# A change to a kernel

A Trainium2 kernel in raw Bass. Each change is traced through the code before it is run; then its result is given, and at the end why.

## The inputs

From the reference program:

~~~python
D_MODEL = 1024
BATCH = 1
SEQ = 256
DEPTH = 2
GRID_W = 64
CTX_LEN = 256
N_MIXERS = 2
N_A_LAYERS = (DEPTH + 1) // 2
N_B_LAYERS = DEPTH // 2
D_FF = 2816
N_MOD = 9
EPS = 1e-6
ROPE_BASE = 10000.0
Q_BLOCK = 128
NEG_INF = -1e30
A_HEADS = 8
A_HEAD_DIM = 64
A_V_DIM = 2 * A_HEAD_DIM
A_QKV_COLS = 3 * A_HEADS * A_V_DIM
A_WIDTH = A_HEADS * A_V_DIM
B_Q_HEADS = 16
B_KV_HEADS = 4
B_HEAD_DIM = 64
B_GROUP = B_Q_HEADS // B_KV_HEADS
B_QKV_COLS = (B_Q_HEADS + 2 * B_KV_HEADS) * B_HEAD_DIM
B_WIDTH = B_Q_HEADS * B_HEAD_DIM
WINDOW = 128
BAND_BLOCK = 128
HEAD_DIM = 64
NORM_EPS = 1e-6
RWKV_HEADS = 8
RWKV_WIDTH = RWKV_HEADS * HEAD_DIM
RWKV_DECAY_RANK = 64
RWKV_ICLR_RANK = 64
RWKV_GATE_RANK = 128
RWKV_GN_EPS = 64e-5
NSA_Q_HEADS = 8
NSA_KV_GROUPS = 2
NSA_CMP_LEN = 32
NSA_CMP_STRIDE = 16
NSA_CMP_HIDDEN = 256
NSA_SEL_BLOCK = 64
NSA_SEL_TOPN = 16
NSA_WINDOW = 512
NSA_FORCE_SCORE = 1e9
SWA_Q_HEADS = 8
SWA_KV_HEADS = 2
SWA_WINDOW = 128
REL_BUCKETS = 32
PEER_HEADS = 8
def setup_inputs(seed=0):
    out = dict(first_inputs(seed))
    for name, value in second_inputs(seed + 1).items():
        if name != "x":
            out[name + "_2"] = value
    return out
def setup_inputs(seed=0):
    import zlib
    import numpy as np
    out = dict(_drawn_inputs(seed))
    spreads = {}
    factors = {'b_q_gain': 6.371,
     'b_k_gain': 6.087,
     'b_sink': 8.0,
     'ln2_w_2': 3.203,
     'lnf_w_2': 2.844,
     'rwkv_k_k_2': 4.841,
     'rwkv_ln_w_2': 4.67,
     'rwkv_ln_b_2': 4.17,
     'nsa_pe_k_2': 7.796,
     'swa_sinks_2': 7.122}
    for name, (base, spread) in spreads.items():
        noise = np.random.default_rng([zlib.crc32(name.encode()), seed]).standard_normal(out[name].shape)
        drawn = base * np.exp(spread * noise) if base else spread * noise
        out[name] = __import__('jax').numpy.asarray(drawn.astype(out[name].dtype))
    for name, factor in factors.items():
        out[name] = (out[name] * factor).astype(out[name].dtype)
    return out
~~~

## The kernel

This version passes the check below. Parts that the changes do not touch are left out, as marked.

~~~python
import math
from contextlib import ExitStack
import numpy as np
import concourse.bass as bass
from concourse import mybir
P = 128
F32 = mybir.dt.float32
F32R = mybir.dt.float32r
U32 = mybir.dt.uint32
I32 = mybir.dt.int32
ALU = mybir.AluOpType
ACT = mybir.ActivationFunctionType
AX = mybir.AxisListType.X
D = 1024
DC = D // P
LAT, CTX = 256, 256
TOK = LAT + CTX
# ... lines 18 to 21 left out
HD = 64
# ... lines 23 to 29 left out
RC = RW // P
CH = 64
GN_EPS = 64e-5
DECAY = -math.exp(-0.5)
N_CMP, CMP_LEN, CMP_STRIDE = 15, 32, 16
# ... lines 35 to 47 left out
IN = dict(rw=0, nq=1792, nkc=2304, nvc=2432, nks=2560, nvs=2688, nkw=2816, nvw=2944, ngate=3072,
# ... lines 49 to 51 left out
def weight_plan():
    plan = []
    def add(name, layer, row, col, width=1):
        if len(plan) % W_TILE + width > W_TILE:
            while len(plan) % W_TILE:
                plan.append(None)
        plan.append((name, layer, row, col, width))
        plan.extend(["+"] * (width - 1))
# ... lines 60 to 77 left out
    def square(name, layer, cols, rows=D, abreast=1):
        for k in range(rows // P):
            for c in cols[:abreast]:
                add(name, layer, k * P, c)
        for c in cols[abreast:]:
            for k in range(rows // P):
                add(name, layer, k * P, c)
    ffn("pre", 0)
    align()
    square("a_w_qkv", 0, range(0, 2 * D, P), abreast=2)
    for half in range(2):
        for k in range(DC):
            add("a_w_qkv", 0, k * P, 2 * D + half * 512, 4)
    align()
    square("a_w_o", 0, range(0, D, P), abreast=4)
# ... lines 93 to 95 left out
    square("b_w_qkv", 0, range(0, D + 256, P), abreast=2)
    for k in range(DC):
        add("b_w_qkv", 0, k * P, D + 256, 2)
    align()
    square("b_w_o", 0, range(0, D, P), abreast=4)
    ffn("post", 1)
    align()
    for l in range(2):
        for n in MIX_ORDER:
            square("w_in", l, [n * P])
# ... lines 106 to 120 stand in the diff
        align()
        for m in range(DC):
            for i, name in enumerate(("w_br_a", "w_br_b", "w_br_c")):
                if i:
                    square("w_in", l, [IN["gates"] + i * D + m * P])
                square(name, l, [m * P], RW)
        square("w_out", l, range(0, D, P))
        for i in range(2 * PEER_H):
            square("peer_wq", l, [i * P])
# ... lines 130 to 155 left out
CONST_AT, N_CONST = columns([
# ... lines 157 to 166 left out
def constants():
# ... lines 168 to 186 left out
    pos = np.stack([t // 64, t % 64]).astype(np.float32)
# ... lines 188 to 204 left out
    fold = np.zeros((4, 2, N_CMP + 1, 2, N_CMP), np.float32)
# ... lines 206 to 219 left out
    def __init__(self, sem, unit=1):
        self.sem, self.unit, self.seen = sem, unit, {}
    def due(self, eng, n=1):
        self.seen[id(eng)] = self.seen.get(id(eng), 0) + n
        return self.unit * self.seen[id(eng)]
class Ring:
    def __init__(self, full, free, bufs):
        self.full, self.free, self.bufs = full, free, bufs
        self.claimed, self.taken = 0, 0
    def given_back(self, n=1):
        return max(self.claimed + n - len(self.bufs), 0)
    def filled(self, n=1):
        return self.taken + n
    def coming(self):
        return self.bufs[self.claimed % len(self.bufs)]
    def claim(self):
        self.claimed += 1
        return self.bufs[(self.claimed - 1) % len(self.bufs)]
    def take(self):
        self.taken += 1
        return self.bufs[(self.taken - 1) % len(self.bufs)]
def model_kernel(nc, wstream, adastream, cond, vecs, consts, onehots, tokens, peer_uv, out):
    ctx = ExitStack()
    with ctx:
        def sem(name):
            return ctx.enter_context(nc.semaphore(name))
        def sb(name, shape, dt=F32):
            return ctx.enter_context(nc.sbuf_tensor(name, shape, dt))
        def signal(name, unit=1):
            return Signal(sem(name), unit)
        def ring(name, bufs):
            return Ring(sem(name + "_full"), sem(name + "_free"), bufs)
        xT = sb("xT", [P, DC, TOK])
        hT = sb("hT", [P, DC, TOK])
# ... lines 254 to 262 left out
        with ExitStack() as split:
            def part(name, *shape):
                return split.enter_context(nc.sbuf_tensor(name, [P, *shape], F32R))
# ... lines 266 to 276 left out
        ps = ctx.enter_context(nc.psum_tensor("ps", [P, 8, 512], F32))
        def const(name, i=0, w=None):
            at, width = CONST_AT[name]
            w = w or width
            return cst[:, at + i * w:at + (i + 1) * w]
        def v(name, i=0, w=1):
            at = VEC_AT[name][0] + i
            return vec[:, at:at + w]
# ... lines 285 to 318 left out
        D_ = ring("psd", [ps[:, i, :] for i in range(4)])
        A_ = ring("psa", [ps[:, 4 + i, :] for i in range(4)])
# ... lines 321 to 336 left out
        class Weights:
            def __init__(self, pe):
                self.pe, self.at, self.owed, self.tile = pe, 0, 0, None
            def next(self, *key, width=1):
                while PLAN[self.at] in (None, "+"):
                    self.at += 1
                assert PLAN[self.at] == (*key, width), (PLAN[self.at], key, width)
                tile, b = divmod(self.at, W_TILE)
                if self.tile != tile:
                    self.pe.wait_ge(w_full[tile % W_SLOTS], 16 * (tile // W_SLOTS + 1))
                    if self.tile is not None:
                        self.owed += 1
                    self.tile = tile
                self.at += 1
                return wt[:, tile % W_SLOTS, b * P:(b + width) * P]
# ... lines 352 to 356 left out
        def make_mm(pe, W):
            def mm(o, lhsT, rhs, start=True, stop=True, inc=None, **kw):
                ins = pe.matmul(o, lhsT, rhs, start=start, stop=stop, **kw)
                if inc is not None:
                    ins.then_inc(inc, 1)
                elif W.owed and not start:
                    ins.then_inc(w_free, 1)
                    W.owed -= 1
                return ins
            return mm
        def pe_project(pe, W, mm, name, l, cols, T, ring_of, src, parts_ready=False):
# ... lines 368 to 385 left out
        def dve_part(dve, step, k, T, sq=hT, total=None):
# ... lines 387 to 399 left out
        def pe_parts(pe, mm, T, idle=0):
# ... lines 401 to 420 left out
        def act_squares(act, step, T):
            load_ln_exp(act)
            for k in range(DC):
                act.activation(hT[:, k, 0:T], xT[:, k, 0:T], ACT.Square).then_inc(sq_ready.sem, 1)
# ... lines 425 to 436 left out
        def dve_residual(dve, step, m, l, which, T, last, nxt=None):
# ... lines 438 to 467 left out
        def groups_of(name, layer, cols, col=0):
# ... lines 469 to 473 left out
        class SplitHi:
# ... lines 475 to 478 left out
            def ahead(self):
                if self.left:
# ... lines 481 to 484 left out
                    self.act.activation(hi, raw_group(g), ACT.Copy).then_inc(w_hi_ready.sem, 1)
# ... lines 486 to 504 left out
        class SplitWeights:
            def __init__(self, pe, W):
                self.pe, self.W, self.group, self.owed = pe, W, None, 0
            def next(self, *key, width=1):
                W = self.W
                while PLAN[W.at] in (None, "+"):
                    W.at += 1
                assert PLAN[W.at] == (*key, width), (PLAN[W.at], key)
                group, b = divmod(W.at, GROUP)
                if self.group != group:
                    self.pe.wait_ge(split_ring.full, split_ring.filled())
                    self.bufs = split_ring.take()
                    if self.group is not None:
                        self.owed += 1
                    self.group = group
                W.at += 1
                return [w[:, b * P:(b + width) * P] for w in self.bufs]
            def mm(self, o, pairs, start, stop, inc):
                for i, (a, b) in enumerate(pairs):
                    ins = self.pe.matmul(o, a, b, start=start and i == 0, stop=stop and i == len(pairs) - 1)
                if inc is not None:
                    ins.then_inc(inc, 1)
                elif self.owed and not start:
                    ins.then_inc(split_ring.free, 1)
                    self.owed -= 1
# ... lines 530 to 539 left out
        def pe_by_chunk(pe, SW, columns, T, key, before=lambda k: None):
# ... lines 541 to 560 left out
        def pe_split_project(pe, SW, name, cols, T, r, abreast=0, before=lambda k: None):
# ... lines 562 to 616 left out
        def dve_xn(dve, k, T):
            dve.tensor_tensor(hT[:, k, 0:T], xT[:, k, 0:T], rstd[:, 0:T], ALU.mult).then_inc(xn_ready.sem, 1)
# ... lines 619 to 634 left out
        def act_first_norm(act, step, groups, T):
            act_squares(act, step, T)
            weights = SplitHi(act, groups, 0, BEGUN)
            for k in range(DC):
# ... lines 639 to 641 left out
                act.activation(h_hi[:, k, 0:T], hT[:, k, 0:T], ACT.Copy).then_inc(h_hi_ready.sem, 1)
# ... lines 643 to 657 left out
        def dve_split_norm(dve, step, groups, l, sub, T, abreast=False):
            weights = SplitLo(dve, step, groups, BEGUN, BEGUN)
            dve.wait_ge(rstd_ready.sem, rstd_ready.due(dve))
            for k in range(DC + 2):
                if k < DC:
                    if k == DC - 1:
                        dve_scaled(dve, step, k, T, l, sub)
                    dve.tensor_tensor(hT[:, k, 0:T], hT[:, k, 0:T], rstd[:, 0:T], ALU.mult).then_inc(xn_ready.sem, 1)
# ... lines 666 to 683 left out
        def pe_ffn(pe, W, mm, which, l, T, idle=0, first=False):
# ... lines 685 to 713 left out
        def act_ffn(act, step, which, l, sub, T, following, first=False):
# ... lines 715 to 727 left out
            def hidden(j):
                act.wait_ge(raw_ready.sem, raw_ready.due(act))
                act.activation(hid_hi[:, j, 0:T], hid_raw[:, 0:T], ACT.Copy).then_inc(hid_hi_ready.sem, 1)
# ... lines 731 to 749 left out
        def dve_ffn(dve, step, which, l, sub, T, following, ada=(), nxt=None, first=False):
# ... lines 751 to 793 left out
        def pe_heads(pe, SW, mm, name, cols):
            n = len(cols)
            for i in range(n + 2):
# ... lines 797 to 805 left out
                if i >= 2:
# ... lines 807 to 809 left out
                    mm(D_.claim()[:, 0:LAT], const("rot"), qn).then_inc(D_.full, 1)
        def act_heads(act, step, n, weights):
            for i in range(n + 1):
                if i < n:
# ... lines 814 to 818 left out
                    act.activation(raw, bank, ACT.Copy).then_inc(raw_ring.full, 1)
# ... lines 820 to 859 left out
        def pe_a_qkv(pe, W, mm):
            SW = SplitWeights(pe, W)
            pe_heads(pe, SW, mm, "a_w_qkv", range(0, 2 * D, P))
            for half in range(2):
                pe.wait_ge(D_.free, D_.given_back(4))
                banks = [D_.claim() for _ in range(4)]
# ... lines 866 to 876 left out
        def dve_a_qkv(dve, step):
# ... lines 878 to 881 left out
            for half in range(2):
                for _ in range(DC // 2):
                    weights.ahead()
                for t in range(4):
                    dve.wait_ge(D_.full, D_.filled())
                    bank = D_.take()
                    dve.tensor_copy(vA[:, t, half * 512:(half + 1) * 512], bank).then_inc(D_.free, 1)
# ... lines 889 to 917 left out
        SA, SB, SN = Attention("a"), Attention("b"), Attention("n")
        def keys_of(q):
            return (0, TOK) if q < QT else (LAT, TOK)
        def pe_a_attend(pe, W, mm):
            n = len(A_UNITS)
            for i in range(n + LAG + 1):
                if i < n:
# ... lines 925 to 929 left out
                    for c in range(2):
                        r = slice(c * HD, (c + 1) * HD)
                        mm(s[:, c, 0:k1 - k0], qT[r, h, q * P:(q + 1) * P], kT[r, h, k0:k1],
                           inc=SA.scored if c else None)
# ... lines 934 to 953 left out
        def act_a_attend(act):
            n = len(A_UNITS)
            for i in range(n + LAG):
                if i >= LAG:
# ... lines 958 to 961 left out
                    act.activation(turned[u % 4][:, 0:w // P, :],
                                   turn_banks[u % 2][:, 0:w].rearrange("p (a b) -> p a b", b=P),
                                   ACT.Copy).then_inc(SA.kept, 1)
# ... lines 965 to 1017 left out
        def act_a_out(act, step):
            load_ln_exp(act)
            weights = SplitHi(act, with_next(groups_of("a_w_o", 0, D), ffn_groups("post", 0)), ahead=1)
            for h in range(A_HEADS + 2):
# ... lines 1022 to 1034 left out
                if h >= 2:
                    act.wait_ge(raw_ready.sem, raw_ready.due(act))
                    act.activation(h_hi[:, h - 2, :], oT[:, h - 2, :], ACT.Copy).then_inc(h_hi_ready.sem, 1)
# ... lines 1038 to 1080 left out
        def pe_b_qkv(pe, W, mm):
# ... lines 1082 to 1084 left out
            banks = [D_.claim() for _ in range(4)]
# ... lines 1086 to 1092 left out
            for g in range(B_KV):
                pe.wait_ge(D_.free, D_.given_back())
                r = slice(g % 2 * HD, (g % 2 + 1) * HD)
                mm(D_.claim(), const("sel", g % 2, P)[r, :], kB[r, g // 2, :]).then_inc(D_.full, 1)
# ... lines 1097 to 1147 left out
        def act_b_attend(act):
            n = len(B_PAIRS)
            for i in range(n + LAG):
                if i >= LAG:
                    u = i - LAG
                    act.wait_ge(SB.turned, u + 1)
                    act.activation(b_turned[u % 3], ps[:, 4:6].rearrange("p x (a b) -> p x a b", b=P),
                                   ACT.Copy).then_inc(SB.kept, 1)
# ... lines 1156 to 1232 left out
        def copy_out(dve, dst, w):
            dve.wait_ge(D_.full, D_.filled())
            bank = D_.take()
            dve.tensor_copy(dst, bank[:, 0:w]).then_inc(D_.free, 1)
# ... lines 1237 to 1254 left out
        ROWS = [slice(i * CH, (i + 1) * CH) for i in range(2)]
# ... lines 1256 to 1260 left out
        mix_ready = signal("mix_ready")
        level_ready, turned_ready = signal("level_ready"), signal("turned_ready")
        act_ready = signal("act_ready")
        to_act = signal("to_act")
# ... lines 1265 to 1267 left out
        def pe_rwkv_in(pe, W, mm, l):
            def project(n):
                pe_project(pe, W, mm, "w_in", l, [n * P], LAT, lambda _: D_, hT, parts_ready=n == MIX_ORDER[0])
# ... lines 1271 to 1277 left out
            pe.wait_ge(act_ready.sem, act_ready.due(pe))
# ... lines 1279 to 1284 left out
            pe.wait_ge(mix_ready.sem, mix_ready.due(pe))
# ... lines 1286 to 1290 left out
            pe.wait_ge(mix_ready.sem, mix_ready.due(pe))
# ... lines 1292 to 1294 left out
        def act_rwkv_in(act, step, l):
            act.wait_ge(to_act.sem, to_act.due(act))
            step(act.activation(zs[0:64, 12, :], zs[0:64, 12, :], ACT.Tanh))
            step(act.activation(zs[:, 13, :], zs[:, 13, :], ACT.Sigmoid))
            act.sem_inc(act_ready.sem, 1)
            for m in range(RC):
                for dst, bias in ((ld, "w0"), (iclr, "a0")):
                    act.wait_ge(A_.full, A_.filled())
                    bank = A_.take()
                    act.activation(dst[:, m], bank[:, 0:LAT], ACT.Sigmoid, bias=v(bias, l * RC + m)).then_inc(A_.free, 1)
            for m in range(RC):
                act.wait_ge(A_.full, A_.filled())
                bank = A_.take()
                act.activation(gate[:, m], bank[:, 0:LAT], ACT.Copy).then_inc(A_.free, 1)
            act.drain().then_inc(to_dve.sem, 1)
            load_ln_exp(act)
            act.wait_ge(to_act.sem, to_act.due(act))
# ... lines 1312 to 1321 left out
            act.wait_ge(to_act.sem, to_act.due(act))
            act_rsqrt(act, step, lcum, lcum, 1.0, 0.0)
            act.sem_inc(to_dve.sem, 1)
        def dve_rwkv_in(dve, step, l):
# ... lines 1326 to 1341 left out
            dve.sem_inc(to_act.sem, 1)
# ... lines 1343 to 1346 left out
            dve.sem_inc(mix_ready.sem, 1)
# ... lines 1348 to 1353 left out
            dve.sem_inc(to_act.sem, 1)
# ... lines 1355 to 1361 left out
            dve.sem_inc(to_act.sem, 1)
# ... lines 1363 to 1366 left out
            dve.sem_inc(mix_ready.sem, 1)
# ... lines 1368 to 1382 left out
        def pe_rwkv_core(pe, W, mm, l):
            def gram(a, b, t):
                pe.wait_ge(D_.free, D_.given_back(2))
                banks = [D_.claim() for _ in range(2)]
                for u in range(4):
                    for c in range(2):
                        x = slice(t * P + c * CH, t * P + (c + 1) * CH)
                        for g, r in enumerate(ROWS):
                            mm(banks[g][ROWS[c], u * CH:(u + 1) * CH], a[r, u, x], b[r, u, x],
                               inc=D_.full if u == 3 and c else None)
# ... lines 1393 to 1409 left out
            def turn(t, g):
                pe.wait_ge(mix_ready.sem, mix_ready.due(pe))
# ... lines 1412 to 1414 left out
            for level in range(1, LEVELS):
# ... lines 1416 to 1422 left out
                for t, g in CHAINS:
                    pe.wait_ge(act_ready.sem, act_ready.due(pe))
# ... lines 1425 to 1428 left out
            for t in range(2):
                for g in range(2):
                    pe.wait_ge(mix_ready.sem, mix_ready.due(pe))
                    by_rows(A_, LAK[t][g], lambda u, c, r: vtok[r, t, (2 * u + g) * HD:(2 * u + g + 1) * HD])
                pe.wait_ge(A_.free, A_.given_back(2))
                banks = [A_.claim() for _ in range(2)]
                for u in range(4):
                    for g in range(2):
                        f = slice((2 * u + g) * HD, (2 * u + g + 1) * HD)
                        for c, r in enumerate(ROWS):
                            mm(banks[c][ROWS[g], u * CH:(u + 1) * CH], atok[r, t, f], XT[t][g][r, u, :],
                               inc=A_.full if u == 3 and g else None)
            for t, g in CHAINS:
                pe.wait_ge(act_ready.sem, act_ready.due(pe))
                by_rows(A_, XT[t][g], lambda u, c, r: W1[t][g][r, u, :])
        def act_rwkv_core(act, step, l):
            for dst in (vtok, atok, btok, ktok):
                for t in range(2):
                    act.wait_ge(A_.full, A_.filled())
                    bank = A_.take()
                    act.activation(dst[:, t], bank, ACT.Copy).then_inc(A_.free, 1)
# ... lines 1450 to 1464 left out
            for t in range(2):
                for g in range(2):
                    rows_out(W1[t][g], act_ready)
                for c in range(2):
                    act.wait_ge(A_.full, A_.filled())
                    bank = A_.take()
                    act.activation(xat[:, :, t, c * CH:(c + 1) * CH],
                                   bank[:, 0:4 * CH].rearrange("p (u j) -> p u j", j=CH), ACT.Copy).then_inc(A_.free, 1)
            for t, g in CHAINS:
                rows_out(by_group(utok, t)[:, :, g, :])
        def dve_rwkv_core(dve, step, l):
# ... lines 1476 to 1500 left out
            for t in range(2):
                for g in range(2):
# ... lines 1503 to 1505 left out
                    dve.sem_inc(mix_ready.sem, 1)
                    level_of(t, g, 1)
                    dve.sem_inc(level_ready.sem, 1)
            for level in range(1, LEVELS):
# ... lines 1510 to 1517 left out
                for t, g in CHAINS:
                    added(XT[t][g])
                    dve.sem_inc(mix_ready.sem, 1)
# ... lines 1521 to 1524 left out
        N_ = ring("nsa_p", [ps[:, 6], ps[:, 7]])
        NSA_COLS = [*range(IN["nq"], IN["nvs"], P), IN["nkw"]]
# ... lines 1527 to 1529 left out
        def pe_rwkv_out(pe, W, mm, l):
            place = [0, None]
            def project(steps):
                for _ in range(steps):
                    n, k = divmod(place[0], DC)
                    place[0] += 1
                    if k == 0:
                        pe.wait_ge(N_.free, N_.given_back())
                        place[1] = N_.claim()
                    mm(place[1][:, 0:LAT], W.next("w_in", l, k * P, NSA_COLS[n]), hT[:, k, 0:LAT], k == 0, k == DC - 1,
                       N_.full if k == DC - 1 else None)
            for c in range(LAT // CH):
                t, r = c // 2, ROWS[c % 2]
                if c:
                    pe.wait_ge(mix_ready.sem, mix_ready.due(pe))
                    pe.wait_ge(D_.free, D_.given_back(2))
                    banks = [D_.claim() for _ in range(2)]
                    for u in range(4):
                        for g, q in enumerate(ROWS):
                            mm(banks[g][r, u * HD:(u + 1) * HD], xat[q, u, t, r], state[c - 1][q, u, :],
                               inc=D_.full if u == 3 else None)
                    project(CHAIN_STEPS)
                if c < LAT // CH - 1:
                    if c:
                        pe.wait_ge(mix_ready.sem, mix_ready.due(pe))
# ... lines 1555 to 1563 left out
            pe.wait_ge(mix_ready.sem, mix_ready.due(pe))
            banks = y_banks_of[l] = []
            for m in range(RC):
                pe.wait_ge(D_.free, D_.given_back())
                bank = D_.claim()
                banks.append(bank)
                for t in range(2):
                    for i, (a, b) in enumerate(((vtok, lrk), (utok, lrb))):
                        for hh, q in enumerate(ROWS):
                            h = 2 * m + hh
                            mm(bank[q, t * P:(t + 1) * P], a[:, t, h * HD:(h + 1) * HD], b[:, t, h, :], i == 0, False)
                    for c in range(max(2 * t, 1), 2 * t + 2):
                        for hh, q in enumerate(ROWS):
# ... lines 1577 to 1579 left out
            project(4)
            for m in range(RC):
                pe.wait_ge(mix_ready.sem, mix_ready.due(pe))
                mm(banks[m][:, LAT:2 * LAT], const("centre"), y_[:, m], inc=centred.sem)
            project(6)
            for m in range(RC):
                pe.wait_ge(act_ready.sem, act_ready.due(pe))
                pe.wait_ge(gn_ring.free, gn_ring.given_back())
# ... lines 1588 to 1594 stand in the diff
        def dve_rwkv_out(dve, step, l):
            def projected(n):
                dve.wait_ge(N_.full, N_.filled())
                bank = N_.take()[:, 0:LAT]
                if n < RC:
                    dve.tensor_scalar(fN[:, n, :], bank, SCALE, None, ALU.mult).then_inc(N_.free, 1)
                else:
                    dve.tensor_copy(fN[:, n, :], bank).then_inc(N_.free, 1)
            for c in range(LAT // CH):
                t, r = c // 2, ROWS[c % 2]
                if c:
                    for g in range(2):
# ... lines 1607 to 1609 left out
                        step(dve.tensor_tensor(o, o, bank[r, 0:256].rearrange("p (u f) -> p u f", f=HD), ALU.add))
                        dve.sem_inc(D_.free, 1)
                    dve.sem_inc(mix_ready.sem, 1)
                if c < LAT // CH - 1:
# ... lines 1614 to 1624 left out
                    dve.sem_inc(mix_ready.sem, 1)
                    if c:
                        projected(c - 1)
            projected(2)
            for m in range(RC):
                dve.wait_ge(D_.full, D_.filled())
                step(dve.tensor_copy(y_[:, m], D_.take()[:, 0:LAT]))
                dve.sem_inc(mix_ready.sem, 1)
            projected(3)
            for m in range(RC):
                dve.wait_ge(to_dve.sem, to_dve.due(dve))
                step(dve.scalar_tensor_tensor(out=y_[:, m], in0=y_banks_of[l][m][:, LAT:2 * LAT],
                                              scalar=v("ln_w", l * RC + m), in1=rstd_y[:, m], op0=ALU.mult, op1=ALU.mult))
                dve.sem_inc(D_.free, 1)
# ... lines 1639 to 1645 stand in the diff
                act.wait_ge(centred.sem, centred.due(act))
                step(act.activation(sqk_y[:, m], y_banks_of[l][m][:, LAT:2 * LAT], ACT.Square))
                act.sem_inc(act_ready.sem, 1)
            for m in range(RC):
                act.wait_ge(gn_ring.full, gn_ring.filled())
                bank = gn_ring.take()
                act_rsqrt(act, step, rstd_y[:, m], bank[:, 0:LAT], 1.0 / HD, const("gn_eps"))
                act.sem_inc(gn_ring.free, 1)
                act.sem_inc(to_dve.sem, 1)
        Q_ = Carve(B0)
        fN = ada_t[:, :, :].rearrange("p a b -> p (a b)").rearrange("p (m t) -> p m t", t=LAT)
        dup = Q_(4, 2, LAT)
        vsw = Q_(2, 3, P)
        ngate = Q_(2, 24)
        zpe = Q_(2, 16, 2, N_CMP + 1)
        hidc = Q_(2, 2, 30)
        hid_parts = Q_(2, 2 * P)
        kcmp = Q_(30)
        vcmp = Q_(2, HD)
        sc = Q_(8, N_CMP)
        pcT = Q_(QT, 8, P)
        mx8 = Q_(8)
        fS = Q_(5, LAT)
        dupS = Q_(2, LAT)
        vS = Q_(2, P)
        n_scores, n_probs, n_even = ([Q_(2, 2, LAT) for _ in range(3)] for _ in range(3))
# ... lines 1672 to 1695 stand in the diff
                for k in range(16):
# ... lines 1697 to 1779 stand in the diff
                for u in range(4):
                    for half, r in enumerate(ROWS):
                        mm(banks[half][:, u * N_CMP:(u + 1) * N_CMP], fN[r, u, q * P:(q + 1) * P],
                           kcmp[r, (u // 2) * N_CMP:(u // 2 + 1) * N_CMP], inc=D_.full if u == 3 else None)
                pe_project(pe, W, mm, "w_in", l, [IN["sq"] + (2 * q + i) * P for i in range(2)], LAT, lambda _: D_, hT)
                pe.wait_ge(mix_ready.sem, mix_ready.due(pe))
                for half in range(2):
                    pe.wait_ge(A_.free, A_.given_back())
                    bank = A_.claim()
                    for u in range(4):
                        ins = pe.transpose(bank[0:N_CMP, u * P:(u + 1) * P], sc[:, 4 * half + u, :], ident)
                    ins.then_inc(A_.full, 1)
            pe_project(pe, W, mm, "w_in", l, [IN["sk"]], LAT, lambda _: D_, hT)
            pe.wait_ge(D_.free, D_.given_back(2))
            banks = [D_.claim() for _ in range(2)]
            for k in range(DC):
                w = W.next("w_in", l, k * P, IN["sv"])
                for t in range(2):
                    mm(banks[t][:, 0:P], hT[:, k, t * P:(t + 1) * P], w, k == 0, k == DC - 1,
                       D_.full if k == DC - 1 else None)
            pe.wait_ge(mix_ready.sem, mix_ready.due(pe))
            for g in range(2):
                pe.wait_ge(D_.free, D_.given_back())
                mm(D_.claim()[:, 0:LAT], const("sel", g, P)[ROWS[g], :], fS[ROWS[g], 4, :]).then_inc(D_.full, 1)
        def act_nsa_cmp(act, step):
            for q in range(QT):
                act.wait_ge(to_act.sem, to_act.due(act))
# ... lines 1807 to 1815 left out
        def dve_cmp_swa(dve, step):
            def wide(a):
                return a.unsqueeze(2).to_broadcast([P, 8, N_CMP])
# ... lines 1819 to 1821 left out
            for q in range(QT):
                mask = const("cmp", q, N_CMP).unsqueeze(1).to_broadcast([P, 4, N_CMP])
                for half in range(2):
                    dve.wait_ge(D_.full, D_.filled())
                    bank = D_.take()
                    step(dve.scalar_tensor_tensor(out=sc[:, half::2, :],
                                                  in0=bank[:, 0:4 * N_CMP].rearrange("p (a b) -> p a b", b=N_CMP),
                                                  scalar=1.0, in1=mask, op0=ALU.mult, op1=ALU.add))
                    dve.sem_inc(D_.free, 1)
                step(dve.tensor_reduce(mx8, sc, AX, ALU.max))
                step(dve.tensor_scalar(mx8, mx8, NEG / 10, None, ALU.max))
                step(dve.tensor_tensor(sc, sc, wide(mx8), ALU.subtract))
                dve.sem_inc(to_act.sem, 1)
                scaled_out(fS[:, 2 * q, :])
                dve.wait_ge(to_dve.sem, to_dve.due(dve))
# ... lines 1837 to 1842 stand in the diff
                scaled_out(fS[:, 2 * q + 1, :])
                dve.wait_ge(to_dve.sem, to_dve.due(dve))
            copy_out(dve, fS[:, 4, :], LAT)
            for t in range(2):
                copy_out(dve, vS[:, t, :], P)
            dve.drain().then_inc(mix_ready.sem, 1)
            for g in range(2):
                copy_out(dve, dupS[:, g, :], LAT)
        N_PAIRS = [(kind, u, q) for u in range(4) for q in range(QT) for kind in ("nsa", "swa")]
        PARTS = dict(nsa=2, swa=1)
        n_banks = [ps[:, 0:2], ps[:, 2:4]]
        n_values = ps[:, 6]
        F_ = ring("gate_a", [ps[:, 7]])
# ... lines 1856 to 1862 left out
        def pe_rel(pe, W, mm, l):
# ... lines 1864 to 1880 left out
            for i in range(n + LAG + 1):
# ... lines 1882 to 1905 left out
                if i > LAG:
                    w = i - LAG - 1
                    kind, u, q = N_PAIRS[w]
                    values, cmp = values_in[kind], kind == "nsa"
# ... lines 1910 to 1925 left out
        def act_rel(act, l):
            n = len(N_PAIRS)
            base = l * n
            for i in range(n + LAG):
                if i >= LAG:
# ... lines 1931 to 1934 left out
                    act.activation(n_turned[w % 3][:, :, 0:nb, :],
                                   ps[:, 4:6, 0:nb * P].rearrange("p x (a b) -> p x a b", b=P),
                                   ACT.Copy).then_inc(SN.kept, 1)
                if i < n and i % 2:
                    act.wait_ge(F_.full, F_.filled())
                    act.activation(gate_a[:, i // 2, :], F_.take()[:, 0:LAT], ACT.Copy).then_inc(F_.free, 1)
# ... lines 1941 to 2068 left out
        def act_merge(act, step, l):
            weights = SplitHi(act, merge_groups(l), ahead=1)
            for n, (whole, hi, _) in enumerate(TO_SPLIT):
                act.activation(hi, whole, ACT.Copy).then_inc(h_hi_ready.sem, 1)
                if n in (3, 7, 11):
                    weights.ahead()
            for n in range(N_MERGE + 1):
# ... lines 2076 to 2087 left out
                if n and n % 3 == 0:
                    m = n // 3 - 1
                    act.wait_ge(raw_ready.sem, raw_ready.due(act))
                    act.activation(merged_hi[:, m], merged[:, m], ACT.Copy).then_inc(h_hi_ready.sem, 1)
# ... lines 2092 to 2210 left out
        def act_peer_squares(act, t):
            for half in range(2):
                seg = slice(4 * half, 4 * half + 4), slice(t * P, (t + 1) * P)
                act.wait_ge(res_ready.sem, res_ready.due(act))
                act.activation(hT[:, seg[0], seg[1]], xT[:, seg[0], seg[1]], ACT.Square).then_inc(part_ready.sem, 1)
# ... lines 2216 to 2273 left out
        def act_peer(act, step, l):
# ... lines 2275 to 2289 left out
            for i, (t, h) in enumerate(HEADS):
# ... lines 2291 to 2296 left out
                for s in range(h * PEER_K, (h + 1) * PEER_K):
# ... lines 2298 to 2303 left out
                    act.activation(diag[n % DIAGS], ident, ACT.Copy, scale=a[:, 1:2]).then_inc(diag_ready.sem, 1)
# ... lines 2305 to 2371 left out
        def dve_peer(dve, step, l, base):
# ... lines 2373 to 2377 left out
            for i, (t, h) in enumerate(HEADS):
# ... lines 2379 to 2384 left out
                for s in range(h * PEER_K, (h + 1) * PEER_K):
# ... lines 2386 to 2389 left out
                    n += 1
                    if s % PEER_K:
                        next(coming, None)
                assert next(coming, None) is None
                if (t, h) == (1, 1):
                    dve_peer_out(dve, step, 0, base + SLOTS)
            dve_peer_out(dve, step, 1, base + N_SLOTS)
        block = ctx.enter_context(nc.Block())
# ... lines 2398 to 2404 stand in the diff
            W = Weights(pe)
            mm = make_mm(pe, W)
            def b_out():
                pe_bias(pe, mm)
                SW = SplitWeights(pe, W)
                pe.wait_ge(D_.free, D_.given_back())
                keep_on(pe, D_.coming(), 4)
# ... lines 2412 to 2446 left out
        def _(act):
            step = Stepper(act, act_chain)
            def b_out():
                load_ln_exp(act)
                weights = SplitHi(act, with_next(groups_of("b_w_o", 0, D), ffn_groups("post", 1)), ahead=1)
                for k in range(DC):
                    act.activation(h_hi[:, k, 0:LAT], oB[:, k, :], ACT.Copy).then_inc(h_hi_ready.sem, 1)
# ... lines 2454 to 2561 left out
        def _(sp):
# ... lines 2563 to 2569 left out
            sp.wait_ge(phase_done, 4 * max(phases.values()))
            sp.dma_start(out, hT[:, :, 0:LAT]).then_inc(out_done.sem, 16)
            sp.wait_ge(out_done.sem, 16)
def pack(inputs):
# ... lines 2574 to 2611 left out
    for n, e in enumerate(PLAN):
        if isinstance(e, tuple):
            name, l, r, c, width = e
# ... lines 2615 to 2638 left out
~~~

## The check

Each version is built for the chip and then run in the instruction-level simulator with its race detector on. The run must end, and the outputs must be finite and agree with the reference within bounds. A version can fail by a data race, a semaphore race, a deadlock, NaN or inf, wrong values, a read of memory that it has not written, or a refusal by the build. The simulator fills memory that was never written with NaN and refuses most reads of bytes that still belong to an earlier tile. The race detector takes semaphore waits and drains, with what follows from them, as order. Queue order serves between TensorE's matmuls and transposes, except in the row-tile case below; on another engine it does not order a compute instruction's write after an earlier compute instruction's read, whatever the distance. It also counts as data races, when nothing orders them, two engines on one PSUM bank and 32-partition quadrant, reads included; two matmuls from different row tiles of one tiling mode into one bank and quadrant; and two Pool instructions in which different Q7 cores both read or both write the same 16 partitions, the cores being counted from each operand's start partition. A wait on an engine's compute instruction covers its earlier compute instructions. Most reads of SBUF or PSUM bytes last written under another tensor's name are refused, padding included.

## Change 1, to the kernel above

~~~diff
--- before.py
+++ after.py
@@ -106,15 +106,14 @@
             if n in AFTER_MIX:
                 add(AFTER_MIX[n], l, 0, 0, 4)
         square("w_in", l, [*range(IN["nq"], IN["nvs"], P), IN["nkw"]])
-        for c, width in ((IN["nvs"], 1), (IN["nvw"], 2)):
-            for k in range(DC):
-                add("w_in", l, k * P, c, width)
+        square("w_in", l, [IN["nvs"]])
         for name in ("nsa_ck", "nsa_cv"):
             for k in range(16):
                 add(name + "_w1", l, k * P, 0, 2)
-        for name in ("nsa_ck", "nsa_cv"):
-            for k in range(2):
-                add(name + "_w2", l, k * P, 0)
+        square("nsa_ck_w2", l, [0], 2 * P)
+        for k in range(DC):
+            add("w_in", l, k * P, IN["nvw"], 2)
+        square("nsa_cv_w2", l, [0], 2 * P)
         square("w_in", l, range(IN["sq"], IN["sv"], P))
         square("w_in", l, [IN["sv"]])
         square("w_in", l, range(IN["gates"], IN["gates"] + D, P))
@@ -1588,7 +1587,9 @@
                 mm(gn_ring.claim()[:, 0:LAT], bones, sqk_y[:, m]).then_inc(gn_ring.full, 1)
                 if m:
                     project(3)
-            project(21)
+            project(13)
+            pe_doubled(pe, mm, l, (0, 1))
+            project(8)
             assert place[0] == len(NSA_COLS) * DC
         sqk_y = fm(8 + 1)
         rstd_y = fm(3)
@@ -1639,7 +1640,10 @@
                 step(dve.scalar_tensor_tensor(out=y_[:, m], in0=y_[:, m], scalar=v("ln_b", l * RC + m), in1=bonus[:, m],
                                               op0=ALU.add, op1=ALU.add))
                 step(dve.tensor_tensor(oa[:, m], y_[:, m], gate[:, m], ALU.mult))
-                projected(RC + m)
+                if m < RC - 1:
+                    projected(RC + m)
+            dve_offsets(dve, step, l, 0)
+            projected(2 * RC - 1)
         def act_rwkv_out(act, step, l):
             load_ln_exp(act)
             for m in range(RC):
@@ -1672,24 +1676,17 @@
         n_turned = [Q_(2, 4, P) for _ in range(3)]
         st2 = Q_(8, 4, 4)
         swa_neg = Q_(8)
+        kcmp_ready = signal("kcmp_ready")
+        ngate_ready = signal("ngate_ready")
+        def pe_doubled(pe, mm, l, cols):
+            for i in cols:
+                pe.wait_ge(N_.free, l * len(NSA_COLS) + RC + i + 1)
+                for g in range(2):
+                    pe.wait_ge(D_.free, D_.given_back())
+                    r = ROWS[g]
+                    mm(D_.claim()[:, 0:LAT], const("sel", g, P)[r, :], fN[r, RC + i, :]).then_inc(D_.full, 1)
         def pe_nsa_in(pe, W, mm, l):
-            def doubled(cols):
-                for i in cols:
-                    for g in range(2):
-                        pe.wait_ge(D_.free, D_.given_back())
-                        r = ROWS[g]
-                        mm(D_.claim()[:, 0:LAT], const("sel", g, P)[r, :], fN[r, 4 + i, :]).then_inc(D_.full, 1)
-            doubled((0, 1))
-            for c, width in ((IN["nvs"], 1), (IN["nvw"], 2)):
-                pe.wait_ge(D_.free, D_.given_back(2))
-                banks = [D_.claim() for _ in range(2)]
-                for k in range(DC):
-                    w = W.next("w_in", l, k * P, c, width=width)
-                    for t in range(2):
-                        mm(banks[t][:, 0:width * P], hT[:, k, t * P:(t + 1) * P], w, k == 0, k == DC - 1,
-                           D_.full if k == DC - 1 else None)
-            doubled((2, 3))
-            for n, name in enumerate(("nsa_ck", "nsa_cv")):
+            def compress(n, name):
                 pe.wait_ge(mix_ready.sem, mix_ready.due(pe))
                 pe.wait_ge(A_.free, A_.given_back())
                 bank = A_.claim()
@@ -1697,83 +1694,103 @@
                     r = slice(k % 4 * 32, k % 4 * 32 + 32)
                     mm(bank[r, 0:2 * P], zpe[:, n, k].rearrange("p g c -> p (g c)"),
                        W.next(name + "_w1", l, k * P, 0, width=2), k < 4, k >= 12, A_.full if k == 15 else None)
-            for n, name in enumerate(("nsa_ck", "nsa_cv")):
+            def folded(n):
                 pe.wait_ge(act_ready.sem, act_ready.due(pe))
                 pe.wait_ge(A_.free, A_.given_back())
                 bank = A_.claim()
                 for h in range(2):
                     mm(bank[:, h * 30:(h + 1) * 30], hid_parts[:, n, h * P:(h + 1) * P], const("fold"),
                        inc=A_.full if h else None)
-            for n, name in enumerate(("nsa_ck", "nsa_cv")):
-                pe.wait_ge(act_ready.sem, act_ready.due(pe))
-                if n == 0:
-                    pe.wait_ge(D_.free, D_.given_back())
-                    bank = D_.claim()
-                    for k in range(2):
-                        w = W.next(name + "_w2", l, k * P, 0)
-                        for half in range(2):
-                            mm(bank[half * HD:(half + 1) * HD, 0:30], w[:, 0:HD], hidc[:, n, k, :], k == 0, k == 1,
-                               D_.full if k and half else None)
-                else:
-                    pe.wait_ge(D_.free, D_.given_back(2))
-                    banks = [D_.claim() for _ in range(2)]
-                    for k in range(2):
-                        w = W.next(name + "_w2", l, k * P, 0)
-                        for g in range(2):
-                            mm(banks[g][0:N_CMP, 0:HD], hidc[:, n, k, g * N_CMP:(g + 1) * N_CMP], w[:, 0:HD],
-                               k == 0, k == 1, D_.full if k else None)
+            def values(banks, c, width, ks, full):
+                for k in ks:
+                    w = W.next("w_in", l, k * P, c, width=width)
+                    for t in range(2):
+                        mm(banks[t][:, 0:width * P], hT[:, k, t * P:(t + 1) * P], w, k == 0, k == DC - 1,
+                           full if k == DC - 1 else None)
+            pe.wait_ge(A_.free, A_.given_back(2))
+            values([A_.claim() for _ in range(2)], IN["nvs"], 1, range(DC), A_.full)
+            compress(0, "nsa_ck")
+            pe_doubled(pe, mm, l, (2,))
+            folded(0)
+            compress(1, "nsa_cv")
+            pe.wait_ge(act_ready.sem, act_ready.due(pe))
+            pe.wait_ge(D_.free, D_.given_back())
+            bank = D_.claim()
+            for k in range(2):
+                w = W.next("nsa_ck_w2", l, k * P, 0)
+                for half in range(2):
+                    mm(bank[half * HD:(half + 1) * HD, 0:30], w[:, 0:HD], hidc[:, 0, k, :], k == 0, k == 1,
+                       D_.full if k and half else None)
+            pe_doubled(pe, mm, l, (3,))
+            pe.wait_ge(D_.free, D_.given_back(2))
+            banks = [D_.claim() for _ in range(2)]
+            values(banks, IN["nvw"], 2, range(2), None)
+            folded(1)
+            values(banks, IN["nvw"], 2, range(2, DC), D_.full)
+            pe.wait_ge(act_ready.sem, act_ready.due(pe))
+            pe.wait_ge(D_.free, D_.given_back(2))
+            banks = [D_.claim() for _ in range(2)]
+            for k in range(2):
+                w = W.next("nsa_cv_w2", l, k * P, 0)
+                for g in range(2):
+                    mm(banks[g][0:N_CMP, 0:HD], hidc[:, 1, k, g * N_CMP:(g + 1) * N_CMP], w[:, 0:HD],
+                       k == 0, k == 1, D_.full if k else None)
         def act_nsa_in(act, step, l):
-            act.wait_ge(to_act.sem, to_act.due(act))
-            step(act.activation(ngate, vsw[:, :, 2, 0:24], ACT.Sigmoid))
             act.preload_act_table_set("gelu_and_others")
+            for t in range(2):
+                act.wait_ge(A_.full, A_.filled())
+                act.activation(vsw[:, t, 0, :], A_.take()[:, 0:P], ACT.Copy).then_inc(A_.free, 1)
             for n in range(2):
                 act.wait_ge(A_.full, A_.filled())
                 bank = A_.take()
                 step(act.activation(hid_parts[:, n, :], bank[:, 0:2 * P], ACT.Copy))
                 act.sem_inc(A_.free, 1)
                 act.sem_inc(act_ready.sem, 1)
-            for n in range(2):
                 act.wait_ge(A_.full, A_.filled())
                 bank = A_.take()
                 step(act.activation(hidc[:, n, :, :].rearrange("p h c -> p (h c)"), bank[:, 0:60], ACT.Gelu))
                 act.sem_inc(A_.free, 1)
                 act.sem_inc(act_ready.sem, 1)
+            act.preload_act_table_set("sigmoid_and_others")
+            act.wait_ge(to_act.sem, to_act.due(act))
+            act.activation(ngate, vsw[:, :, 2, 0:24], ACT.Sigmoid).then_inc(ngate_ready.sem, 1)
+        def dve_offsets(dve, step, l, n):
+            if n == 0:
+                step(dve.memset(zpe.rearrange("p a b c d -> p (a b c) d")[:, :, N_CMP:], 0.0))
+            dve.wait_ge(D_.full, D_.filled(2))
+            banks = [D_.take()[:, 0:LAT].rearrange("p (c l x) -> p c l x", l=8, x=2) for _ in range(2)]
+            for par in range(2):
+                r = slice(par * HD, (par + 1) * HD)
+                for a in range(2):
+                    pos = v(("pe_k", "pe_v")[n], l * 16 + a * 8, 8)[r, :]
+                    for g in range(2):
+                        o = zpe[r, n, a * 8:(a + 1) * 8, g, 0:N_CMP].rearrange("p l c -> p c l")
+                        ins = dve.tensor_tensor(o, banks[g][r, a:a + N_CMP, :, par],
+                                                pos.unsqueeze(1).to_broadcast([HD, N_CMP, 8]), ALU.add)
+            step(ins)
+            dve.sem_inc(D_.free, 2)
+            dve.sem_inc(mix_ready.sem, 1)
         def dve_nsa_in(dve, step, l):
-            def doubled(cols):
-                for i in cols:
-                    for g in range(2):
-                        dve.wait_ge(D_.full, D_.filled())
-                        bank = D_.take()
-                        step(dve.tensor_copy(dup[:, i, g, :], bank[:, 0:LAT]))
-                        dve.sem_inc(D_.free, 1)
-            pads = zpe.rearrange("p a b c d -> p (a b c) d")[:, :, N_CMP:]
-            step(dve.memset(pads, 0.0))
-            doubled((0, 1))
-            for n, name in enumerate(("pe_k", "pe_v")):
-                for par in range(2):
-                    r = slice(par * HD, (par + 1) * HD)
-                    tokens16 = dup[r, n].rearrange("p g (c l x) -> p g c l x", l=8, x=2)
-                    for a in range(2):
-                        pos = v(name, l * 16 + a * 8, 8)[r, :]
-                        for g in range(2):
-                            o = zpe[r, n, a * 8:(a + 1) * 8, g, 0:N_CMP].rearrange("p l c -> p c l")
-                            step(dve.tensor_tensor(o, tokens16[:, g, a:a + N_CMP, :, par],
-                                                   pos.unsqueeze(1).to_broadcast([HD, N_CMP, 8]), ALU.add))
-                dve.sem_inc(mix_ready.sem, 1)
-            for t in range(2):
-                copy_out(dve, vsw[:, t, 0, :], P)
+            def doubled(i):
+                for g in range(2):
+                    copy_out(dve, dup[:, i, g, :], LAT)
+            dve_offsets(dve, step, l, 1)
+            doubled(2)
+            dve.wait_ge(D_.full, D_.filled())
+            bank = D_.take()
+            step(dve.tensor_copy(kcmp, bank[:, 0:30]))
+            dve.sem_inc(D_.free, 1)
+            dve.sem_inc(kcmp_ready.sem, 1)
+            doubled(3)
             for t in range(2):
                 copy_out(dve, vsw[:, t, 1:3, :].rearrange("p a b -> p (a b)"), 2 * P)
             dve.drain().then_inc(to_act.sem, 1)
-            doubled((2, 3))
-            dve.wait_ge(D_.full, D_.filled())
-            bank = D_.take()
-            dve.tensor_copy(kcmp, bank[:, 0:30]).then_inc(D_.free, 1)
             for g in range(2):
                 dve.wait_ge(D_.full, D_.filled())
                 bank = D_.take()
                 dve.tensor_copy(vcmp[0:N_CMP, g, :], bank[0:N_CMP, 0:HD]).then_inc(D_.free, 1)
         def pe_cmp_swa(pe, W, mm, l):
+            pe.wait_ge(kcmp_ready.sem, kcmp_ready.due(pe))
             for q in range(QT):
                 pe.wait_ge(D_.free, D_.given_back(2))
                 banks = [D_.claim() for _ in range(2)]
@@ -1837,6 +1854,8 @@
                 step(dve.tensor_reduce(mx8, sc, AX, ALU.add))
                 step(dve.tensor_scalar(mx8, mx8, 1e-30, None, ALU.max))
                 step(dve.reciprocal(mx8, mx8))
+                if q == 0:
+                    dve.wait_ge(ngate_ready.sem, ngate_ready.due(dve))
                 step(dve.tensor_tensor(mx8, mx8, ngate[:, q].rearrange("p (h i) -> p h i", i=3)[:, :, 0], ALU.mult))
                 step(dve.tensor_tensor(sc, sc, wide(mx8), ALU.mult))
                 dve.sem_inc(mix_ready.sem, 1)
@@ -2398,7 +2417,7 @@
         GATHER_STAGE = 17
         SPLIT_STAGES = (1, 3, 4, 5, 6, 8, 9, 16, 24)
         N_STAGES = 10 + 2 * 8 + 1
-        RUN_ON = (0, 3, 4)
+        RUN_ON = (0, 3, 4, 12, 13, 20, 21)
         out_done = signal("out_done", 16)
         @block.tensor
         def _(pe):
~~~

### Trace

**Step 1. The diff, hunk by hunk.**
- Plan: nvs is placed alone, then the w1 blocks, `nsa_ck_w2`, nvw (width 2), `nsa_cv_w2`.
- `pe_rwkv_out`: `project(21)` becomes 13, `pe_doubled` for columns 0 and 1, then 8. Touches ring `D_` (ps 0-3) and ring `N_` (ps 6, 7).
- `dve_rwkv_out`: `projected(RC + m)` only for m < 3, then `dve_offsets(…, 0)`, then `projected(2 * RC - 1)`.
- New signals `kcmp_ready` and `ngate_ready`; `pe_doubled` waits on `N_.free`.
- `pe_nsa_in`: nvs values move from `D_` to ring `A_` (ps 4-7); compress, fold and values are interleaved.
- `act_nsa_in`: evacuates the nvs values into `vsw`, and runs the sigmoid last.
- `dve_nsa_in`: only `dve_offsets` 1, copies of columns 2 and 3, `kcmp`, `vsw` parts and `vcmp`.
- `pe_cmp_swa` and `dve_cmp_swa`: waits on the two new signals.
- `RUN_ON` gains 12, 13, 20, 21.

**Step 2. Does the weight order match the plan?**
PE takes nvs (8), `nsa_ck_w1` (16), `nsa_cv_w1` (16), `nsa_ck_w2` (2), nvw (2 then 6), `nsa_cv_w2` (2). The plan lists the same order: `square("nsa_ck_w2", l, [0], 2 * P)` gives two rows, and the nvw loop has width 2. The assert in `Weights.next` holds.

**Step 3. Do the projection counts close?**
`NSA_COLS` has 1792 to 2560 in steps of 128, seven columns, plus nkw: eight columns, 64 steps. The split 13 + 8 keeps 21, and the rest came to 43. After the 13 the place is 56, so columns 0-6 are complete. The last 8 steps are column 7. At its first step PE waits for `N_.given_back()`, which is 6 in layer 0, and claims bank 7 % 2 = 1, that is ps 7.

**Step 4. Can the new handoff in stage 12 deadlock?**
`pe_doubled` waits for `N_.free` at 5 and 6 in layer 0. DVE reaches these through `projected(4)` and `projected(5)` in its m loop. `projected(6)` needs column 6, which PE finished before `pe_doubled`. The four `D_` claims need the four y banks freed, and DVE frees them in the same loop. Then `dve_offsets(0)` takes two filled banks, gives two back, and `projected(7)` waits for column 7, which PE issues without needing anything further from DVE. No cycle is formed.

**Step 5. Are the operands of `dve_offsets` legal and ordered?**
Each `tensor_tensor` has one PSUM input (`banks[g]`) and one SBUF input (`pos`), which satisfies the Trainium skill's PSUM page: at most one tensor input from PSUM. Of the `tensor_tensor` instructions only the last is passed to `step`, but a wait on it covers the earlier ones, so `dve.sem_inc(mix_ready.sem, 1)` is a fair signal for `zpe`. Whether `zpe` shares bytes with live stage-12 buffers depends on the omitted `Carve` and `fm` layouts, so that stays undecided.

**Step 6. What does the open boundary expose?**
`N_STAGES = 10 + 2 * 8 + 1` and `GATHER_STAGE = 17` agree with layer 0 having `rwkv_out` at 12 and `nsa_in` at 13. The code that reads `RUN_ON` is left out. The name, and the new `ngate_ready` and `kcmp_ready` waits, fit removal of the phase wait. With both 12 and 13 listed, the boundary 12 to 13 is open whether an entry means before or after a stage. Likewise 20 to 21.

Across this boundary two rings share banks 6 and 7: `A_ = ring("psa", [ps[:, 4 + i, :] …])` covers ps 4-7, and `N_ = ring("nsa_p", [ps[:, 6], ps[:, 7]])` covers two of them. Their `free` semaphores are separate. Can PE write ps 7 through `A_` while DVE still reads column 7 through `N_`?

**Step 7. Running the `A_` claims by hand.**
DVE order at the end of stage 12 is: `projected(6)` (ps 6), `dve_offsets(0)` with `D_.free` + 2 and `mix_ready` + 1, then `projected(7)` reading ps 7 with `N_.free` to 8.

PE order after column 7 is as follows:
- `pe.wait_ge(A_.free, A_.given_back(2))`: counts ACT's old releases only. Values claim two `A_` banks.
- `compress(0)`: waits `mix_ready`, met by `dve_offsets(0)`, which precedes `projected(7)`. Third `A_` claim.
- `pe_doubled(…, (2,))`: waits `N_.free` for 4 + 2 + 1 = 7, met by `projected(6)`. Its two `D_` claims need two frees beyond the y banks, exactly those of `dve_offsets(0)`.
- `folded(0)`: waits `act_ready`, which ACT raises after copying the bank of `compress(0)`. Fourth `A_` claim.

Apart from the waits of its own `step`, ACT on that path waits only on `A_.full`. Weight waits follow DMA completions and PE releases. No printed wait so far needs `projected(7)`. The first that does is `compress(1)`, whose `mix_ready` comes from `dve_offsets(1)`, after `projected(7)` on the DVE.

Four consecutive claims of a four-bank ring include ps 7, whatever the starting position. Starting at ps 4, `folded(0)` writes ps 7; at ps 5, `compress(0)`; at ps 6 or ps 7, the values matmuls. Each is a PE write that may run beside `dve.tensor_copy(fN[:, n, :], bank)` for n = 7. In the latter cases the next PE matmuls can overwrite column 7 before it is copied.

The Trainium skill's PSUM page states that the hardware neither arbitrates nor stalls two engines on one bank and quadrant. TensorE order sets the old and new PE writes in sequence but says nothing about the DVE read between them.

**Step 8. Is bank 6 covered?**
Column 6 sits in ps 6. For a write by `compress(0)` or `folded(0)`, the `mix_ready` wait covers `projected(6)`. If the values matmuls land on ps 6, only column 7's claim protects them, and it waits for six frees, so `projected(6)` is also open. The layer's nsa claims visible here rise from 8 to 10, which moves the position between layers, but the left-out claims keep the exact position unknown. Step 7 does not depend on it.

**Step 9. Remaining places.**
- `kcmp`: written through `step`, then `kcmp_ready`; PE waits before the scores. Closed.
- `ngate`: ACT increments `ngate_ready` on the sigmoid itself, and DVE waits at q == 0. Closed.
- Sigmoid input: `vsw[:, :, 2, 0:24]` is ordered by `dve.drain().then_inc(to_act.sem, 1)`.
- `D_` order for `nsa_in`: doubled 1 (issued already in `pe_rwkv_out`), doubled 2, kcmp, doubled 3, nvw, cv on PE; DVE takes the same sequence.

**Step 10. Weighing.**
No deadlock, wrong operand or weight mismatch appears in printed lines. The ps 7 overlap between `A_` writes and the `projected(7)` read lacks an ordering wait for every ring position, provided that `RUN_ON` removes the phase wait. The forecast is a data race on a PSUM bank, met first in layer 0 at the 12 to 13 boundary. Wrong values in `fN` would be a possible consequence.

Verdict before the run: it fails with a data race (chance of passing: 12 in 100).

### Result

The version failed with a data race.

~~~text
PsumBankConflict: PSUM bank conflict (core 0): DVE READ(ps) and the earlier PE WRITE(ps) both use PSUM bank 7, partitions 0-31, and nothing orders them: the earlier instruction is PE instruction #9359 and engine DVE is only synchronized with PE instructions through #9358.
Prior Instruction I-10880 :  PE Matmult wait:S[psa_free]>=229 out=[dt.float32@ps_set+3584:[[4096, 128], [1, 128]]] in=[dt.float32@wt_set+3072:[[6144, 128], [1, 128]], dt.float32@hT_set:[[4096, 128], [1, 128]]] start_tensor_calc=True stop_tensor_calc=False tile_size=(128, 128) tile_position=(0, 0) 
Current Instruction I-35179 : DVE TensorCopy wait:S[nsa_p_full]>=8 out=[dt.float32@ada_t_set+1792:[[2048, 128], [1, 256]]] in=[dt.float32@ps_set+3584:[[4096, 128], [1, 256]]]  update:S[nsa_p_free]++1
~~~

## Trying a fix

Step 7 of the trace found this fault. The message fixes the position: `psa_free` at 229 means 231 earlier claims, and 231 mod 4 is 3, so the first nvs values matmul writes bank 7 while DVE's column 7 copy, waiting for `nsa_p_full` at 8, still reads it.

~~~diff
--- before.py
+++ after.py
@@ -1709,4 +1709,5 @@
                            full if k == DC - 1 else None)
             pe.wait_ge(A_.free, A_.given_back(2))
+            pe.wait_ge(N_.free, N_.given_back(2))
             values([A_.claim() for _ in range(2)], IN["nvs"], 1, range(DC), A_.full)
             compress(0, "nsa_ck")
~~~

`N_.given_back(2)` equals every `N_` claim so far, so PE writes no `A_` bank before `projected(6)` and `projected(7)` have released banks 6 and 7. DVE reaches both copies from work that PE has already issued, so no cycle forms, in either layer. ACT's writes to `vsw` then also follow DVE's stage 12 work. The remaining risk is a second race over the newly opened boundaries, in buffers whose layout is left out. Chance of passing: 79 in 100.

The patched version passed the check.

The run confirms that waiting for every `N_` claim before the nvs values removes the conflict, in both layers; the patched version was not run on a chip. The patch cures the fault. It gives up the overlap of those matmuls with the column 7 copy, including the half that goes to ps 4 in layer 0. The `N_.free` wait of `pe_doubled(pe, mm, l, (2,))` is now already met. The printed lines show no other place to mend.

## Why change 1 failed

A bank reached through two rings needs an order between their users, since neither ring's `free` semaphore covers the other. Before the change nvs used `D_`, and the first `A_` claim in `pe_nsa_in` followed a `mix_ready` that DVE raised after its last `projected`.

The rule comes from the message and the Trainium skill's PSUM page. A chip would be harmed when the two accesses overlap, and column 7 could be overwritten before its copy (not run).

The trace in hindsight. Step 7 decided it: it followed the PE waits and showed that four consecutive claims always reach ps 7. The message settles the starting position that it left open. Step 6 rested on left-out `RUN_ON` code and a guess at stage numbers; the missing order supports it. Step 8 is false where it says that only column 7's claim protects the values on ps 6 and that `projected(6)` is open. The fourth `D_` claim of `pe_doubled(pe, mm, l, (0, 1))`, which PE makes before column 7, waits for the last y bank, and DVE frees that bank at m == 3, after `projected(6)`. In layer 0 the values take ps 7 and 4 in any case. The `zpe` layout doubt in step 5 was left open by the failing run; the patched version, with the same `zpe`, passed.

To carry over. When a change moves matmuls to another ring or opens a stage boundary, list every ring covering the same PSUM banks. Check that each access under one ring's name is ordered against another engine's accesses to the same bank and 32-partition quadrant under the other's, reads and writes alike.
